# A change to a kernel

A Trainium2 kernel in Tile. Each change is traced through the code before it is run; then its result is given, and at the end why.

## The inputs

From the reference program:

~~~python
D_MODEL = 1024
BATCH = 1
SEQ = 1024
DEPTH = 1
HEAD_DIM = 64
NSA_HEADS = 8
NSA_KV = 2
NSA_REP = NSA_HEADS // NSA_KV
RWKV_HEADS = 8
NSA_WIDTH = NSA_HEADS * HEAD_DIM
RWKV_WIDTH = RWKV_HEADS * HEAD_DIM
MIX_WIDTH = NSA_WIDTH + RWKV_WIDTH
KV_WIDTH = NSA_KV * HEAD_DIM
ROPE_DIM = HEAD_DIM // 4
ROPE_THETA = 500000.0
CMP_BLOCK = 32
CMP_STRIDE = 16
CMP_HIDDEN = 256
SEL_BLOCK = 64
SEL_TOPK = 8
WINDOW = 512
Q_BLOCK = 128
DECAY_RANK = 64
ICLR_RANK = 64
RWKV_SHIFT_WIDTH = 3 * RWKV_WIDTH + DECAY_RANK + ICLR_RANK
IN_SIZES = (NSA_WIDTH, KV_WIDTH, KV_WIDTH, KV_WIDTH, KV_WIDTH, KV_WIDTH, KV_WIDTH,
            3 * NSA_HEADS, NSA_WIDTH, RWKV_SHIFT_WIDTH, RWKV_WIDTH)
IN_WIDTH = sum(IN_SIZES)
SCALE = HEAD_DIM ** -0.5
RMS_EPS = 1e-6
GN_EPS = 64e-5
NEG_INF = -1e30
FORCE_BONUS = 1e3
kernel_name = "hymba_nsa_rwkv7_hybrid"
_drawn_inputs = setup_inputs
def setup_inputs(seed: int = 0) -> dict:
    key = jax.random.key(seed)
    ks = jax.random.split(key, 24)
    f32 = jnp.float32
    def nrm(k, shape, scale):
        return jax.random.normal(k, shape, f32) * scale
    L = DEPTH
    return {
        "x": nrm(ks[0], (BATCH, SEQ, D_MODEL), 1.0),
        "norm_g": 1.0 + nrm(ks[1], (L, D_MODEL), 0.05),
        "w_in": nrm(ks[2], (L, D_MODEL, IN_WIDTH), D_MODEL ** -0.5),
        "cmp_pos_k": nrm(ks[3], (L, CMP_BLOCK, HEAD_DIM), 0.1),
        "cmp_w1_k": nrm(ks[4], (L, CMP_BLOCK * HEAD_DIM, CMP_HIDDEN), (CMP_BLOCK * HEAD_DIM) ** -0.5),
        "cmp_w2_k": nrm(ks[5], (L, CMP_HIDDEN, HEAD_DIM), CMP_HIDDEN ** -0.5),
        "cmp_pos_v": nrm(ks[6], (L, CMP_BLOCK, HEAD_DIM), 0.1),
        "cmp_w1_v": nrm(ks[7], (L, CMP_BLOCK * HEAD_DIM, CMP_HIDDEN), (CMP_BLOCK * HEAD_DIM) ** -0.5),
        "cmp_w2_v": nrm(ks[8], (L, CMP_HIDDEN, HEAD_DIM), CMP_HIDDEN ** -0.5),
        "shift_mu": jax.random.uniform(ks[9], (L, RWKV_SHIFT_WIDTH), f32),
        "decay_w0": jax.random.uniform(ks[10], (L, RWKV_WIDTH), f32, -4.0, 1.0),
        "decay_up": nrm(ks[11], (L, DECAY_RANK, RWKV_WIDTH), 0.1 * DECAY_RANK ** -0.5),
        "iclr_a0": nrm(ks[12], (L, RWKV_WIDTH), 0.5),
        "iclr_up": nrm(ks[13], (L, ICLR_RANK, RWKV_WIDTH), 0.5 * ICLR_RANK ** -0.5),
        "k_k": 0.85 + nrm(ks[14], (L, RWKV_WIDTH), 0.05),
        "k_a": 1.0 + nrm(ks[15], (L, RWKV_WIDTH), 0.05),
        "r_k": nrm(ks[16], (L, RWKV_WIDTH), 0.1),
        "gn_w": 1.0 + nrm(ks[17], (L, RWKV_WIDTH), 0.05),
        "gn_b": nrm(ks[18], (L, RWKV_WIDTH), 0.02),
        "w_out": nrm(ks[19], (L, MIX_WIDTH, D_MODEL), MIX_WIDTH ** -0.5),
        "final_g": 1.0 + nrm(ks[20], (D_MODEL,), 0.05),
    }
def setup_inputs(seed=0):
    import zlib
    import numpy as np
    out = dict(_drawn_inputs(seed))
    spreads = {}
    factors = {'cmp_pos_k': 8.0,
     'cmp_w1_k': 3.713,
     'cmp_w2_k': 3.753,
     'cmp_pos_v': 6.011,
     'decay_up': 8.0,
     'k_k': 6.378,
     'k_a': 2.952,
     'gn_w': 3.099,
     'gn_b': 7.681}
    for name, (base, spread) in spreads.items():
        noise = np.random.default_rng([zlib.crc32(name.encode()), seed]).standard_normal(out[name].shape)
        drawn = base * np.exp(spread * noise) if base else spread * noise
        out[name] = __import__('jax').numpy.asarray(drawn.astype(out[name].dtype))
    for name, factor in factors.items():
        out[name] = (out[name] * factor).astype(out[name].dtype)
    return out
~~~

## The kernel

This version passes the check below. Parts that the changes do not touch are left out, as marked.

~~~python
import math
from contextlib import ExitStack
import numpy as np
import concourse.bass as bass
import concourse.tile as tile
from concourse import mybir
from concourse.masks import make_identity
FT = mybir.dt.float32
FR = mybir.dt.float32r
BF = mybir.dt.bfloat16
I32 = mybir.dt.int32
AF = mybir.ActivationFunctionType
OP = mybir.AluOpType
AX = mybir.AxisListType
PSUM = bass.MemoryType.PSUM
DRAM = bass.MemoryType.DRAM
S = 1024
D = 1024
NEG = -1e30
C_Q, C_KC, C_VC, C_KS, C_VS, C_KW, C_VW, C_GL, C_GN, C_R = (
    0, 512, 640, 768, 896, 1024, 1152, 1280, 1304, 1816)
C_K, C_V, C_WD, C_GR = 2328, 2840, 3352, 3480
DECAY = math.exp(-0.5)
def shape_constants():
# ... lines 25 to 34 left out
    pair = np.tile(pair, (2, 1)).astype(f32)
# ... lines 36 to 61 left out
M_PAIR, M_ONES, M_CEN, M_LANE, M_END = 0, 128, 256, 384, 640
L_CM, L_IMP, L_END = 512, 1024, 1097
def trunk_kernel(ctx, tc, x, norm_g, w_in, cmp_pos_k, cmp_w1_k, cmp_w2_k, cmp_pos_v, cmp_w1_v,
# ... lines 65 to 67 left out
    V, A, G, T = nc.vector, nc.scalar, nc.gpsimd, nc.tensor
    def plain(a):
        return a.bitcast(FT) if a.dtype == FR else a
    def dma(o, i):
        return nc.sync.dma_start(plain(o), plain(i))
    def show(name, ap):
        if dbg and name in dbg:
            dma(dbg[name], ap)
    def pool(stack, name, side=None, space=None, bufs=1):
        kw = dict(name=name, bufs=bufs, reuse_waits="tile")
        if side:
            kw["side"] = side
        if space:
            kw["space"] = space
        return stack.enter_context(tc.tile_pool(**kw))
    const = ctx.enter_context(tc.tile_pool(name="const", bufs=1, side="left"))
    small = ctx.enter_context(tc.tile_pool(name="small", bufs=2, side="left"))
    dram = ctx.enter_context(tc.tile_pool(name="dram", bufs=1, space=DRAM))
# ... lines 86 to 88 left out
    def psJ(name="pj"):
        return jps.tile([128, 512], FT, tag="J", name=name, bufs=2)
    def st(dt=FT, name="st"):
        return pj.tile([128, 512], dt, tag="st", name=name, bufs=4)
    def mm(o, l, r, start=True, stop=True):
        return T.matmul(o, l, r, start=start, stop=stop)
    ident = const.tile([128, 128], FT, name="ident")
    make_identity(nc, ident)
    id2 = const.tile([128, 64], FT, name="id2")
    for e in range(2):
        G.tensor_copy(id2[e * 64:e * 64 + 64, :], ident[e * 64:e * 64 + 64, e * 64:e * 64 + 64])
    mi = pj.tile([128, M_LANE - M_ONES], FT, name="mi")
    ones2 = mi[:, 0:128]
    center = mi[:, 128:256]
    pair01 = pj.tile([128, 128], BF, name="pair01")
    rst = pj.tile([128, 512], BF, name="rst")
    G.memset(rst, 1.0)
    G.memset(rst.rearrange("p (c t) -> p c t", t=64)[:, :, 0:1], 0.0)
    cols = const.tile([128, 80], FT, name="cols")
    NP = 73
# ... lines 109 to 122 left out
    dv = const.tile([128, 13 + 4 * 4], FT, name="dv")
    def prepare_constants(prow):
        p = psJ("pcol")
        T.transpose(p[:, :NP], prow[:NP, :], ident[:NP, :NP])
        V.tensor_copy(cols[:, :NP], p[:, :NP])
        V.tensor_scalar(dv[:, 0:13], cols[:, 0:13], -1.0, 1.0, op0=OP.mult, op1=OP.add)
        V.tensor_scalar(dv[:, 13:21], cols[:, 13:21], 0.5, None, op0=OP.mult)
        V.tensor_scalar(dv[:, 21:25], cols[:, 25:29], -0.5, 1.0, op0=OP.mult, op1=OP.add)
        V.tensor_scalar(dv[:, 25:29], cols[:, 25:29], 0.5, None, op0=OP.mult)
    def mu(i):
        return cols[:, i:i + 1]
    def omm(i):
        return dv[:, i:i + 1]
    def hw0(f):
        return dv[:, 13 + f:14 + f]
    def ha0(f):
        return dv[:, 17 + f:18 + f]
    def kkc(f):
        return cols[:, 21 + f:22 + f]
    def ka1(f):
        return dv[:, 21 + f:22 + f]
    def ka2(f):
        return dv[:, 25 + f:26 + f]
    def rkc(f):
        return cols[:, 29 + f:30 + f]
    def gnw(f):
        return cols[:, 33 + f:34 + f]
    def gnb(f):
        return cols[:, 37 + f:38 + f]
    def rsqrt(pool, v, n, tag, wide=None):
        ii = pool.tile([128, n], I32, tag=tag + "i", name=tag + "i")
        y = pool.tile([128, n], FT, tag=tag + "y", name=tag + "y")
        a = pool.tile([128, n], FT, tag=tag + "a", name=tag + "a")
        V.tensor_scalar(ii, v.bitcast(I32), 1, None, op0=OP.arith_shift_right)
        if n == 1:
            hv = pool.tile([128, 1], FT, tag=tag + "h", name=tag + "h")
            V.tensor_scalar(hv, v, -0.5, None, op0=OP.mult)
        V.tensor_scalar(y.bitcast(I32), ii, -1.0, float(0x5F3759DF), op0=OP.mult, op1=OP.add)
        for i in range(3):
            if n == 1:
                V.scalar_tensor_tensor(a, y, hv, y, op0=OP.mult, op1=OP.mult)
            else:
                V.tensor_tensor(a, v, y, op=OP.mult)
                V.scalar_tensor_tensor(a, a, -0.5, y, op0=OP.mult, op1=OP.mult)
            if wide is None or i < 2:
                V.scalar_tensor_tensor(y, a, 1.5, y, op0=OP.add, op1=OP.mult)
            else:
                V.scalar_tensor_tensor(wide, a.unsqueeze(2).to_broadcast([128, n, 64]), 1.5,
                                       y.unsqueeze(2).to_broadcast([128, n, 64]),
                                       op0=OP.add, op1=OP.mult)
        return y
    dQ = dram.tile([512, S], FT, name="dQ")
    dU = dram.tile([128, 3, 512], FR, name="dU")
    dG = dram.tile([2, 40, S], FR, name="dG")
    dQH = dram.tile([512, S], FR, name="dQH")
    dQL = dram.tile([512, S], FR, name="dQL")
    dKHa, dKLa = dram.tile([256, S], FR, name="dKHa"), dram.tile([256, S], FR, name="dKLa")
    dKFa = dram.tile([256, S], FT, name="dKFa")
    dKH, dKL, dKF = ([t[b * 128:b * 128 + 128, :] for b in range(2)] for t in (dKHa, dKLa, dKFa))
    dKC = [dram.tile([128, S], FT, name=f"dKC{b}") for b in range(2)]
    dV = dram.tile([2, S, 128], FT, name="dV")
    dSG = dram.tile([4, 128, S], FT, name="dSG")
    dS = [dram.tile([128, 512], FT, name=f"dS{n}") for n in range(8)]
    dY = dram.tile([4, 128, S], FT, name="dY")
    dM = [dram.tile([4, 128, S], FT, name=f"dM{i}") for i in range(3)]
    dSR = dram.tile([4, 128, S], FT, name="dSR")
    hh = [pj.tile([128, 8, 512], FR, name=f"hh{i}") for i in range(2)]
    hl = [pj.tile([128, 8, 512], FR, name=f"hl{i}") for i in range(2)]
    wv = w_in.rearrange("l (k p) c -> p (l k) c", p=128)
    gt = const.tile([128, 8, 24], FT, name="gt")
    def start_stage():
        sp = pool(start_stack, "start", "right")
        sps = pool(start_stack, "startps", "right", PSUM)
        gb = sp.tile([128, D], FT, name="gb")
        xr = x.rearrange("b (n p) d -> (b n) p d", p=128)
        xts = [sp.tile([128, D], FT, name=f"x{t}") for t in range(8)]
        for c in (slice(0, 512), slice(512, D)):
            dma(xts[0][:, c], xr[0][:, c])
        dma(gb, norm_g.to_broadcast([128, D]))
        wh, wl = [], []
        raws = []
        for q in range(4):
            dma(xts[q + 1], xr[q + 1])
            raw = sp.tile([128, 2, 280], FT, name=f"vr{q}")
            for src, n, dst in ((C_VS, 128, 0), (C_VW, 152, 128)):
                dma(raw[:, :, dst:dst + n], wv[:, 2 * q:2 * q + 2, src:src + n])
            raws.append(raw)
        for t in range(5, 8):
            dma(xts[t], xr[t])
        prow = sp.tile([80, 128], FT, name="prow")
        ups = [sp.tile([128, 512], FT, name=f"up{i}") for i in range(2)]
        pair = sp.tile([128, 128], FT, name="pair")
        load_constants(prow, ups, pair)
        for raw in raws:
            h_ = sp.tile([128, 2, 280], FR, tag="vh", name="vh", bufs=4)
            l_ = sp.tile([128, 2, 280], FR, tag="vl", name="vl", bufs=4)
            A.activation(h_, raw, AF.Copy)
            G.tensor_tensor(l_, raw, h_.bitcast(FT), op=OP.subtract)
            for j in range(2):
                wh.append(h_[:, j, :])
                wl.append(l_[:, j, :])
        for t in range(8):
            xt = xts[t]
            h = sp.tile([128, D], FT, tag="h", name="h", bufs=3)
            ss = small.tile([128, 2], FT, tag="ss", name="ss", bufs=3)
            vv = small.tile([128, 1], FT, tag="vv", name="vv", bufs=3)
            parts = (slice(0, 512), slice(512, D)) if t == 0 else (slice(0, D),)
            for j, c in enumerate(parts):
                A.activation(h[:, c], xt[:, c], AF.Square, accum_out=ss[:, j:j + 1])
            V.tensor_scalar(vv, ss[:, 0:1], 1.0 / D, 1e-6, op0=OP.mult, op1=OP.add)
            if t == 0:
                V.scalar_tensor_tensor(vv, ss[:, 1:2], 1.0 / D, vv, op0=OP.mult, op1=OP.add)
            rs = rsqrt(small, vv, 1, "rs")
            for c in parts:
                V.scalar_tensor_tensor(h[:, c], xt[:, c], rs, gb[:, c], op0=OP.mult, op1=OP.mult)
            half, o = t // 4, slice((t % 4) * 128, (t % 4) * 128 + 128)
            p = sps.tile([128, 1024], FT, tag="ht", name="ht", bufs=2)
            for k in range(8):
                T.transpose(p[:, k * 128:(k + 1) * 128], h[:, k * 128:(k + 1) * 128], ident)
            pv = p.rearrange("p (k t) -> p k t", t=128)
            A.activation(hh[half][:, :, o], pv, AF.Copy)
            V.tensor_tensor(hl[half][:, :, o], pv, hh[half][:, :, o].bitcast(FT), op=OP.subtract)
        for t in range(8):
            half, o = t // 4, slice((t % 4) * 128, (t % 4) * 128 + 128)
            if t == 5:
                prepare_constants(prow)
                G.tensor_copy(pair01, pair)
            p = psJ("pv")
            for k in range(8):
                a, b = hh[half][:, k, o], hl[half][:, k, o]
                mm(p[:, :280], a, wh[k], start=(k == 0), stop=False)
                mm(p[:, :280], b, wh[k], start=False, stop=False)
                mm(p[:, :280], a, wl[k], start=False, stop=(k == 7))
            vs_ = st()
            A.activation(vs_[:, 0:256], p[:, 0:256], AF.Copy)
            dma(dV[:, t * 128:t * 128 + 128, :].rearrange("b t c -> t b c"),
                vs_[:, 0:256].rearrange("p (b c) -> p b c", b=2))
            A.activation(gt[:, t, :], p[:, 256:280], AF.Tanh, scale=0.5)
        V.tensor_scalar(gt, gt, 0.5, 0.5, op0=OP.mult, op1=OP.add)
        up = sp.tile([128, 3, 512], FR, name="up")
        for i in range(2):
            A.activation(up[:, i, :], ups[i], AF.Copy)
            r = slice(i * 64, i * 64 + 64)
            G.tensor_tensor(up[r, 2, :], ups[i][r], up[r, i, :].bitcast(FT), op=OP.subtract)
        dma(dU, up)
        ar_ = sp.tile([40, 2, S], FT, name="augr")
        dma(ar_, aug.rearrange("b p t -> p b t"))
        ag = sp.tile([40, 2, S], FR, name="aug")
        A.activation(ag, ar_, AF.Copy)
        dma(dG.rearrange("b p t -> p b t"), ag)
    def behind(later, earlier):
        if earlier is not None:
            tc.add_manual_dep(later.ins, earlier.ins.name,
                              mybir.DependencyInfo(mybir.DependencyClass.Sync,
                                                   mybir.DependencyReason.DATA), reason="buffer")
        return later
    class Group:
        def __init__(self, name, pieces, use):
            self.name, self.pieces, self.use, self.w = name, pieces, use, []
        def fetch(self, q, after=None):
            ks = slice(4 * q, 4 * q + 4)
            self.raw = pj.tile([128, 4, 128], FT, tag="wr", name=self.name + "r", bufs=1)
            for src, n, dst in self.pieces:
                behind(dma(self.raw[:, :, dst:dst + n], wv[:, ks, src:src + n]), after)
        def split(self, after=None):
            wh = pj.tile([128, 4, 128], FR, tag="wh", name=self.name + "h", bufs=3)
            wl = pj.tile([128, 4, 128], FR, tag="wl", name=self.name + "l", bufs=3)
            behind(A.activation(wh, self.raw, AF.Copy), after)
            self.w.append((wh, wl))
            return behind(V.tensor_tensor(wl, self.raw, wh.bitcast(FT), op=OP.subtract), after)
        def run(self):
            for half in range(2):
                p = psJ("p_" + self.name)
                for k in range(8):
                    wh, wl = (t[:, k % 4, :] for t in self.w[k // 4])
                    a, b = hh[half][:, k, :], hl[half][:, k, :]
                    yield mm(p, wh, a, start=(k == 0), stop=False)
                    yield mm(p, wl, a, start=False, stop=False)
                    ins = mm(p, wh, b, start=False, stop=(k == 7))
                    if k == 7:
                        self.use(p, half)
                    yield ins
    class Filler:
        def __init__(self, groups):
            self.groups, self.at, self.gen, self.i, self.cut = groups, -1, None, 0, None
        def weights(self, ins):
            if self.at + 1 == len(self.groups):
                return
            g = self.groups[self.at + 1]
            if self.i == 2:
                g.fetch(0, self.cut)
            elif self.i == 22:
                g.fetch(1, g.split(ins))
            elif self.i == 40:
                self.cut = g.split(ins)
        def step(self, n):
            while n and self.at < len(self.groups):
                if self.gen is None:
                    self.at += 1
                    if self.at == len(self.groups):
                        return
                    if self.at == 0:
                        for q in range(2):
                            self.groups[0].fetch(q)
                            self.cut = self.groups[0].split()
                    self.gen, self.i = self.groups[self.at].run(), 0
                try:
                    self.weights(next(self.gen))
                    self.i += 1
                    n -= 1
                except StopIteration:
                    self.gen = None
        def through(self, name):
            last = [g.name for g in self.groups].index(name)
            while self.at < last or (self.at == last and self.gen is not None):
                self.step(1)
    def shifted(i, outs):
        last = []
        def use(p, half):
            mt = pj.tile([128, 513], FT, tag="mt", name="mt", bufs=1)
            if half == 0:
                G.memset(mt[:, 0:1], 0.0)
            else:
                G.tensor_copy(mt[:, 0:1], last[0])
            A.activation(mt[:, 1:513], p, AF.Copy, scale=mu(i))
            if half == 0:
                last.append(small.tile([128, 1], FT, tag="last", name="last"))
                G.tensor_copy(last[0], mt[:, 512:513])
            V.scalar_tensor_tensor(outs[half], p, omm(i), mt[:, 0:512], op0=OP.mult, op1=OP.add)
        return use
    wS = pj.tile([128, S], FR, name="wS")
    aS = pj.tile([128, S], FR, name="aS")
    up_f = {}
    state = [None]
    HP = [slice(0, 64), slice(64, 128)]
    OP_ = [slice(64, 128), slice(0, 64)]
    def r2(name, bufs, shape=(128, 512), dt=FT):
        return rw.tile(list(shape), dt, tag=name, name=name, bufs=bufs)
    def e2(name, bufs, shape=(128, 512)):
        return re.tile(list(shape), FT, tag=name, name=name, bufs=bufs)
    def s2t():
        return e2("s2", 5)
    def psb1(tag, bufs=1):
        return lambda name: rps.tile([128, 512], FT, tag=tag, name=name, bufs=bufs)
    psE, psB, psN, psC, psY = psb1("E"), psb1("B", 2), psb1("N"), psb1("C"), psb1("Y")
    def v3(t, n=64):
        return t.rearrange("p (c t) -> p c t", t=n)
    FI = (slice(0, 256), slice(256, 512))
    def wkv_load(n, which=(0, 1, 2)):
        fp, qd = n // 4, n % 4
        ts_ = slice(qd * 256, qd * 256 + 256)
        rkv = U.setdefault(n, dict(rkv=[None] * 3))["rkv"]
        for i in which:
            rkv[i] = e2("mix" + "rkv"[i], 2)
            dma(rkv[i].rearrange("p (f t) -> p f t", f=2),
                dM[i].rearrange("f p t -> p f t")[:, 2 * fp:2 * fp + 2, ts_])
        if qd == 0 and 0 in which:
            up_f[fp] = rw.tile([128, 3, 256], FR, tag="up", name="up", bufs=1)
            dma(up_f[fp], dU[:, :, fp * 256:fp * 256 + 256])
    def wkv_elementwise(n):
        fp, qd = n // 4, n % 4
        r, k, _ = U[n]["rkv"]
        hs = slice(qd * 256, qd * 256 + 256)
        up = up_f[fp]
        sq = s2t()
        for fi in range(2):
            A.activation(sq[:, FI[fi]], k[:, FI[fi]], AF.Square, scale=kkc(2 * fp + fi))
        p = psE("pss")
        for c in range(4):
            mm(p[:, 2 * c:2 * c + 2], sq[:, c * 128:(c + 1) * 128], mi[:, 0:128:64])
        ss = small.tile([128, 8], FT, tag="kss", name="kss")
        V.tensor_scalar(ss, p[:, :8], 1e-24, None, op0=OP.max)
        yield
        rn = s2t()
        rsqrt(small, ss, 8, "krs", v3(rn))
        yield
        p = psE("pw")
        for fi in range(2):
            fs = slice(fi * 128, fi * 128 + 128)
            mm(p[:, FI[fi]], up[:, 0, fs], wS[:, hs], stop=False)
            mm(p[:, FI[fi]], up[0:64, 2, fs], wS[0:64, hs], start=False)
        cum = s2t()
        for fi in range(2):
            A.activation(cum[:, FI[fi]], p[:, FI[fi]], AF.Tanh, bias=hw0(2 * fp + fi), scale=0.5)
        V.tensor_scalar(cum, cum, -0.5 * DECAY, -0.5 * DECAY, op0=OP.mult, op1=OP.add)
        V.tensor_tensor_scan(cum, rst, cum, 0.0, op0=OP.mult, op1=OP.add)
        yield
        P = s2t()
        A.activation(P, cum, AF.Exp)
        iP = s2t()
        A.activation(iP, cum, AF.Exp, scale=-1.0)
        p = psE("pa_")
        for fi in range(2):
            fs = slice(fi * 128, fi * 128 + 128)
            mm(p[:, FI[fi]], up[:, 1, fs], aS[:, hs], stop=False)
            mm(p[:, FI[fi]], up[64:128, 2, fs], aS[64:128, hs], start=False)
        th = s2t()
        for fi in range(2):
            A.activation(th[:, FI[fi]], p[:, FI[fi]], AF.Tanh, bias=ha0(2 * fp + fi), scale=0.5)
        yield
        pn = psE("pn")
        for c in range(4):
            T.transpose(pn[:, c * 128:(c + 1) * 128], rn[:, c * 128:(c + 1) * 128], ident)
        kkn = s2t()
        for fi in range(2):
            V.scalar_tensor_tensor(kkn[:, FI[fi]], k[:, FI[fi]], kkc(2 * fp + fi), pn[:, FI[fi]],
                                   op0=OP.mult, op1=OP.mult)
# ... lines 430 to 447 left out
        PC = small.tile([128, 8], FT, tag="PC", name="PC", bufs=4)
# ... lines 449 to 461 left out
    def wkv_products(n):
# ... lines 463 to 466 left out
        dA = dram.tile([2, 2, 8, 32, 32], FT, tag="dA", name="dA", bufs=2)
        dT = dram.tile([2, 2, 8, 32, 32], FT, tag="dT", name="dT", bufs=2)
# ... lines 469 to 569 left out
    def wkv_chain(n):
# ... lines 571 to 573 left out
        py = psY("py")
        pairs = [(fi, e) for fi in range(2) for e in range(2)]
        for c in range(4):
            pc = psC("pc")
            pv = pc[:, 0:384].rearrange("p (f w) -> p f w", w=192)
            z = small.tile([128, 2, 64], FT, tag="z", name="z", bufs=1)
# ... lines 580 to 608 left out
            if c == 3:
                if n < 7:
                    sq, y = r2("nq", 1), r2("ny", 1)
                else:
                    sq = st(name="nsq")
                    y = pj.tile([128, 513], FT, tag="mt", name="ny7", bufs=1)[:, 0:512]
# ... lines 615 to 619 left out
    def wkv_norm(n):
# ... lines 621 to 626 left out
        vv = small.tile([128, 8], FT, tag="yss", name="yss")
# ... lines 628 to 647 left out
        yield
    def silu2(dst):
        def use(p, half):
            o = st(name="silu")
            A.activation(o, p, AF.Tanh, scale=0.5)
            V.scalar_tensor_tensor(o, o, 1.0, p, op0=OP.add, op1=OP.mult)
            dma(dst[:, half * 512:half * 512 + 512], o)
        return use
    def split_out(scale, dfull, dh, dl, rows0):
        def use(p, half):
            hs = slice(half * 512, half * 512 + 512)
            a, ah, al = st(FT, "spa"), st(FR, "sph"), st(FR, "spl")
            A.activation(a, p, AF.Copy, scale=scale)
            A.activation(ah, a, AF.Copy)
            V.tensor_tensor(al, a, ah.bitcast(FT), op=OP.subtract)
            dma(dfull[rows0:rows0 + 128, hs], a)
            dma(dh[rows0:rows0 + 128, hs], ah)
            dma(dl[rows0:rows0 + 128, hs], al)
        return use
    def rotate():
        ct, sn = c4([128, S], FT, "ropc"), c4([128, S], FT, "rops")
        sets = []
        for src, dh, dl in ((dQ, dQH, dQL), (dKFa, dKHa, dKLa)):
            v = src.rearrange("(h d) t -> h d t", d=64)
            n = v.shape[0] * 8
            a, w = c4([128, S], FT, "ropa"), c4([128, S], FT, "ropw")
# ... lines 674 to 676 left out
            for hf in range(2):
                rows = slice(hf * 64, hf * 64 + n)
                dma(a[rows], v[:, hf * 8:hf * 8 + 8, :])
                dma(w[rows], v[:, 8 - hf * 8:16 - hf * 8, :])
            sets.append((slice(0, 64 + n), n, a, w, dh, dl))
        for i, tb in enumerate((ct, sn)):
            for hf in range(2):
# ... lines 684 to 700 left out
    def compress(b, w1, w2):
        kc = []
        for g in range(2):
            k2 = c4([128, S], FT, "kc2")
            dma(k2[0:64, :], dKC[b][g * 64:g * 64 + 64, :])
            dma(k2[64:128, 0:1023], dKC[b][g * 64:g * 64 + 64, 1:1024])
            kc.append(k2.rearrange("p (b s) -> p s b", s=16))
        w1v = w1.rearrange("l (u p) c -> p (l u) c", p=128)
        w2t = cp.tile([128, 2, 64], FT, tag="w2", name="w2", bufs=1)
        dma(w2t, w2.rearrange("l (n p) d -> p (l n) d", p=128))
        s2 = cp.tile([128, 2, 126], FT, tag="cs2", name="cs2", bufs=1)
        def load(q):
            wt = c4([128, 4, 256], FT, "w1")
            dma(wt, w1v[:, q * 4:q * 4 + 4, :])
            return wt
        def pick(q):
            xt = cp.tile([128, 4, 2, 63], FT, tag="xc", name="xc", bufs=1)
            uh, o = q // 2, (q % 2) * 8
            pos = cols[:, 41 + 16 * b + 4 * q:45 + 16 * b + 4 * q]
            for g, en in enumerate((V, G)):
                en.tensor_tensor(xt[:, :, g, :], kc[g][:, o:o + 8:2, uh:uh + 63],
                                 pos.unsqueeze(2).to_broadcast([128, 4, 63]), op=OP.add)
            return xt
# ... lines 724 to 763 left out
    def load_keys(b):
        k1 = ka.tile([128, 2, S], FR, name=f"k1{b}")
        dma(k1[0:64], dKH[b].rearrange("(g d) t -> d g t", d=64))
        G.tensor_copy(k1[64:128], k1[0:64].bitcast(FT))
        k2 = ka.tile([104, 2, S], FR, name=f"k2{b}")
        dma(k2[0:64], dKL[b].rearrange("(g d) t -> d g t", d=64))
        dma(k2[64:104], dG[b].unsqueeze(1).to_broadcast([40, 2, S]))
        for g in range(2):
            K1[b, g], K2[b, g] = k1[:, g, :], k2[:, g, :]
    def load_values(b):
        t = ka.tile([128, 8, 128], FT, name=f"vt{b}")
        dma(t, dV[b].rearrange("(n p) c -> p n c", p=128))
        vt.append(t)
    def load_queries(i, n):
        L = {"n": n}
        qs = slice(i * 128, i * 128 + 128)
        hv = dQH.rearrange("(h d) t -> d h t", d=64)[:, :, qs]
        lv = dQL.rearrange("(h d) t -> d h t", d=64)[:, :, qs]
        L["qt"] = h2("qt", 1, (128, 4, 128))
        dma(L["qt"], dQ.rearrange("(r p) t -> p r t", p=128)[:, :, qs])
        L["q1"] = aq.tile([128, 8, 128], FR, tag="q1", name="q1", bufs=2)
        dma(L["q1"][0:64], hv)
        dma(L["q1"][64:128], lv)
        for b in range(2):
            L["q2", b] = aq.tile([104, 8, 128], FR, tag="q2", name="q2", bufs=3)
            if n == 0:
                G.tensor_copy(L["q2", b][0:64], L["q1"][0:64].bitcast(FT))
            else:
                dma(L["q2", b][0:64], hv)
        return L
    def compressed(i, L):
# ... lines 795 to 800 left out
        m8 = sm.tile([128, 8], FT, tag="m8", name="m8")
        s8 = p.rearrange("p (h c) -> p h c", c=64)
        V.tensor_reduce(m8, s8, axis=AX.X, op=OP.max)
        pe = h2("pc", 2, (128, 8, 64))
        V.tensor_tensor(pe, s8, m8.unsqueeze(2).to_broadcast([128, 8, 64]), op=OP.subtract)
        A.activation(pe, pe, AF.Exp)
        z8 = sm.tile([128, 8], FT, tag="z8", name="z8")
# ... lines 808 to 811 left out
        gv = gt[:, i, :].rearrange("p (h b) -> p h b", b=3)[:, :, 0]
        pw = h2("pc", 2, (128, 4, 2, 64))
        if i >= 4:
            V.tensor_tensor(pe, pe, z8.unsqueeze(2).to_broadcast([128, 8, 64]), op=OP.mult)
            sp = sm.tile([128, 2, 68], FT, tag="sp", name="sp")
# ... lines 817 to 821 left out
            im = sm.tile([128, 2, 16], FT, tag="im", name="im")
            hf_ = sm.tile([128, 2, 16], FT, tag="imh", name="imh")
# ... lines 824 to 829 left out
            for g in range(2):
                t8 = sm.tile([128, 8], FT, tag="t8", name="t8")
                V.max(t8, im[:, g, :])
                sl = sm.tile([128, 16], FT, tag="sl", name="sl")
# ... lines 834 to 837 left out
        else:
            pg = sm.tile([128, 8], FT, tag="pg", name="pg")
# ... lines 840 to 846 left out
        yield
        pct = h2("pc", 2)
        A.activation(pct, p, AF.Copy)
        p = psM("poc")
        for g in range(2):
            gs = slice(g * 64, g * 64 + 64)
            mm(p[gs, :], vc[gs, :], pct[gs, :])
        L["oc"] = h2("oc", 2)
        A.activation(L["oc"], p, AF.Copy)
        show(f"oc{i}", L["oc"])
        yield
    def span(i, b):
        return 0 if b == 0 else max(0, i - 4)
    def row_max(i, b, L):
        k0 = span(i, b)
        nk = i + 1 - k0
        edge = b == 1 and i >= 4
        lo = k0 + 1 if edge else k0
        q1 = L["q1"]
        bm = sm.tile([128, 8, 16], FT, tag="bm", name="bm")
        for g in range(2):
            for kt, mask in ((i, TRI),) + (((k0, EDGE),) if edge else ()):
                p = psS("pd")
                mm(p, identb, maskb[:, mask:mask + 1, :].to_broadcast([128, 4, 128]), stop=False)
                for r in range(4):
                    mm(p[:, r * 128:(r + 1) * 128], q1[:, g * 4 + r, :],
                       K1[b, g][:, kt * 128:(kt + 1) * 128], start=False, stop=(r == 3))
                j = 2 * (kt - k0)
                V.tensor_reduce(bm[:, g * 4:g * 4 + 4, j:j + 2],
                                p.rearrange("p (r b c) -> p r b c", b=2, c=64), axis=AX.X, op=OP.max)
                yield
        for c0 in range(lo, i, 4):
            w = min(4, i - c0)
            n = 4 // w
            for h0 in range(0, 8, n):
                p = psS("ps")
                for h in range(h0, h0 + n):
                    mm(p[:, (h - h0) * w * 128:(h - h0 + 1) * w * 128], q1[:, h, :],
                       K1[b, h // 4][:, c0 * 128:(c0 + w) * 128])
                j = 2 * (c0 - k0)
                V.tensor_reduce(bm[:, h0:h0 + n, j:j + 2 * w],
                                p[:, :n * w * 128].rearrange("p (h b c) -> p h b c", h=n, c=64),
                                axis=AX.X, op=OP.max)
                yield
        nm = nmt[b][L["n"] % 2]
        if b == 0 and i < 4:
            G.memset(nm[:, 64:96], 0.0)
        if b == 0 and i >= 4:
            for g in range(2):
                v = bm[:, g * 4:g * 4 + 4, :2 * nk]
                V.tensor_tensor(v, v, nm[:, 64 + 16 * g:64 + 16 * g + 2 * nk].unsqueeze(1)
                                .to_broadcast([128, 4, 2 * nk]), op=OP.add)
        V.tensor_reduce(nm[:, 96:104], bm[:, :, :2 * nk], axis=AX.X, op=OP.max, negate=True)
        p = psM("pnm")
        T.transpose(p[:104, :128], nm, ident)
        V.tensor_tensor(L["q2", b][64:104], p[64:104, None, :128].to_broadcast([40, 8, 128]),
                        rowsel[64:104, :].unsqueeze(2).to_broadcast([40, 8, 128]), op=OP.mult)
        yield
    def row_max_pieces(i, b):
        k0 = span(i, b)
        edge = b == 1 and i >= 4
        n = 4 if edge else 2
        for c0 in range(k0 + 1 if edge else k0, i, 4):
            n += 8 // (4 // min(4, i - c0))
        return n + 1
    class Branch:
        def __init__(self, i, b, L):
            self.i, self.b, self.L = i, b, L
            self.k0 = span(i, b)
            self.nk = i + 1 - self.k0
            self.pr, self.acc, self.po = {}, None, None
        def scores(self, kt):
            i, b, L = self.i, self.b, self.L
            w = slice((self.k0 + kt) * 128, (self.k0 + kt + 1) * 128)
            mask = TRI_T if kt == self.nk - 1 else EDGE_T if b == 1 and i >= 4 and kt == 0 else None
            pr = self.pr[kt] = h2("prob", 3, (128, 1024))
            for g in range(2):
                gh = slice(g * 4, g * 4 + 4)
# ... lines 925 to 946 left out
        def finish(self):
            i, b, L = self.i, self.b, self.L
            zz = sm.tile([128, 2, 4], FT, tag="zz", name="zz")
# ... lines 950 to 956 left out
            rr = sm.tile([128, 4, 2], FT, tag="rr", name="rr")
# ... lines 958 to 985 left out
    def load_w_out():
        wn = w_out.rearrange("l (n x) c -> (l n) x c", x=512)
        for half in range(2):
            hs = slice(half * 512, half * 512 + 512)
            for k in (4, 5, 6, 7, 0, 1, 2, 3):
                raw = f4([128, D], FT, "wor")[:, 0:512]
                if k < 4:
                    for g in range(2):
                        r0 = g * 256 + k * 64
                        behind(dma(raw[g * 64:g * 64 + 64, :], wn[0, r0:r0 + 64, hs]), last_exp[0])
                else:
                    behind(dma(raw, wn[1, (k - 4) * 128:(k - 3) * 128, hs]), last_exp[0])
                if half == 0:
                    wo_h[k], wo_l[k] = w4([128, D], FR, "woh"), w4([128, D], FR, "wol")
                A.activation(wo_h[k][:, hs], raw, AF.Copy)
                G.tensor_tensor(wo_l[k][:, hs], raw, wo_h[k][:, hs].bitcast(FT), op=OP.subtract)
                yield
    xr = x.rearrange("b (n p) d -> (b n) p d", p=128)
    orr = out.rearrange("b (n p) d -> (b n) p d", p=128)
    mix = {}
    def split_mix(i, k0, src):
        mh, ml = mix[i]
        A.activation(mh[:, k0:k0 + 4, :], src, AF.Copy)
        V.tensor_tensor(ml[:, k0:k0 + 4, :], src, mh[:, k0:k0 + 4, :].bitcast(FT), op=OP.subtract)
    def mix_rwkv(i):
        qs = slice(i * 128, i * 128 + 128)
        mix[i] = [at.tile([128, 8, 128], FR, tag=n, name=n, bufs=2) for n in ("mh", "ml")]
        yr, sr = a2("yr", 1, (128, 4, 128)), a2("sg", 2, (128, 4, 128))
        dma(yr, dY.rearrange("f p t -> p f t")[:, :, qs])
        dma(sr, dSR.rearrange("f p t -> p f t")[:, :, qs])
        G.tensor_tensor(yr, yr, sr, op=OP.mult)
        A.activation(yr, yr, AF.Copy, scale=0.5)
        split_mix(i, 4, yr)
    def output(i, tags=(0, 0)):
# ... lines 1020 to 1022 left out
        ss = sm.tile([128, 2], FT, tag="oss", name="oss")
# ... lines 1024 to 1037 left out
        vv = sm.tile([128, 1], FT, tag="ovv", name="ovv")
# ... lines 1039 to 1053 left out
    def g_rkv(f, i):
        ts = [None, None]
        sh = shifted(i * 4 + f, ts)
        def use(p, half):
            t = ts[half] = st(name="mix")
            sh(p, half)
            dma(dM[i][f, :, half * 512:half * 512 + 512], t)
        return Group("rkv"[i] + str(f), [((C_R, C_K, C_V)[i] + f * 128, 128, 0)], use)
# ... lines 1062 to 1064 left out
        def use(p, half):
            t = ts[half] = st()
            sh(p, half)
            hs = slice(half * 512, half * 512 + 512)
            lo = st(FR)
            A.activation(t[0:64], t[0:64], AF.Tanh)
            for r, o, d in ((HP[0], HP[1], wS), (HP[1], HP[0], aS)):
                A.activation(d[r, hs], t[r], AF.Copy)
                V.tensor_tensor(lo[r], t[r], d[r, hs].bitcast(FT), op=OP.subtract)
                dma(d[o, hs], lo[r])
        return Group("wda", [(C_WD, 128, 0)], use)
    def g_gr(f):
        return Group(f"gr{f}", [(C_GR + f * 128, 128, 0)], silu2(dSR[f]))
    def g_kc(b):
        def use(p, half):
            a = st(name="kca")
            A.activation(a, p, AF.Copy)
            dma(dKC[b][:, half * 512:half * 512 + 512], a)
        return Group(f"kc{b}", [((C_KC, C_VC)[b], 128, 0)], use)
    def g_k(b):
        return Group(("ks", "kw")[b], [((C_KS, C_KW)[b], 128, 0)], split_out(1.0, dKF[b], dKH[b], dKL[b], 0))
    def g_q(r):
        return Group(f"q{r}", [(C_Q + r * 128, 128, 0)], split_out(0.125, dQ, dQH, dQL, r * 128))
    def g_gn(r):
        return Group(f"gn{r}", [(C_GN + r * 64, 64, 0), (C_GN + 256 + r * 64, 64, 64)], silu2(dSG[r]))
    groups = ([g_wda()] + [g_rkv(f, i) for f in range(4) for i in range(3)] + [g_kc(0), g_kc(1)]
              + [g_k(0), g_k(1)] + [g_q(r) for r in range(4)] + [g_gn(r) for r in range(4)]
              + [g_gr(r) for r in range(4)])
    groups = {g.name: g for g in groups}
    filler = Filler([groups[n] for n in
                     ("wda k0 k1 r0 r1 v0 v1 r2 k2 r3 k3 v2 v3 kc0 kc1 ks kw q0 q1 q2 q3 "
                      "gn1 gn0 gn2 gn3 gr0 gr1 gr2 gr3").split()])
    U = {}
    gate = {}
    def piece(gen):
        with ExitStack() as s_:
            s_.enter_context(tc.high_priority(offset=100000))
            for ins in gate.values():
                s_.enter_context(tc.issue_after(ins.ins))
            return next(gen, None)
    def whole(gen):
        with tc.high_priority(offset=100000):
            for _ in gen:
                pass
    def weave(n, sides, quota):
        chain = wkv_chain(n)
        for j in range(12):
            with tc.high_priority(offset=200000):
                next(chain)
            filler.step(quota // 2)
            for gen in sides.get(j, ()):
                piece(gen)
            filler.step(quota - quota // 2)
        whole(chain)
    TRI, EDGE, TRI_T, EDGE_T = range(4)
    maskb = const.tile([128, 4, 128], BF, name="maskb")
    cmb = const.tile([128, 8, 64], BF, name="cmb")
    kcD = const.tile([128, 2, 2, 64], FT, name="kcD")
    vc = const.tile([128, 64], FT, name="vc")
    cmp_stack = ExitStack()
    def c4(shape, dt, name):
        return cp.tile(shape, dt, tag="c4", name=name, bufs=6)
    def load_masks():
        for h, (m, src) in enumerate(((maskb.rearrange("p a b -> p (a b)"), 0),
                                      (cmb.rearrange("p a b -> p (a b)"), L_CM))):
            lc = st(name="lc")
            dma(lc, late[:, src:src + 512])
            G.tensor_copy(m, lc)
    def open_keys():
        nonlocal cp
        elem_stack.close()
        cp = pool(cmp_stack, "cp", "right")
    cp = None
    filler.through("r1")
    for n in range(2):
        wkv_load(n, (0, 1))
    elem = wkv_elementwise(0)
    for _ in range(7):
        piece(elem)
    whole(wkv_products(0))
    filler.through("v1")
    for n in range(2):
        wkv_load(n, (2,))
    whole(elem)
    whole(wkv_values(0))
    filler.through("r2")
    whole(wkv_elementwise(1))
    filler.through("k2")
    prod = wkv_products(1)
    whole(prod)
    filler.through("r3")
    whole(wkv_inverse(0))
    filler.through("k3")
    load_masks()
    E = mybir.EngineType
    with tc.manual_schedule(engines={E.PE, E.Pool}):
        keys = []
        nxt_elem = wkv_load(2) or wkv_elementwise(2)
        def call(f):
            f()
            yield
        for n in range(8):
            sides = {}
            def side(gen, *steps):
                for j in steps:
                    sides.setdefault(j, []).append(gen)
            elem = nxt_elem
            if n < 7:
                side(wkv_values(n + 1), 0, 1)
                inv = wkv_inverse(n + 1)
            if n < 6:
                side(elem, *((0, 1, 2, 3, 3, 4, 5, 8) if n == 0 else (0, 1, 2, 3, 4, 5, 8)))
            if 0 < n < 7:
                side(prod, 0, 1, 2, 3, 4, 5)
            if n > 0:
                side(wkv_norm(n - 1), 0, 2, 4)
            if n < 6:
                prod = wkv_products(n + 2)
                side(prod, 6, 7, 7, 10, 11)
            if n < 5:
                def ahead(n=n):
                    if n == 1:
                        filler.through("v3")
                    wkv_load(n + 3)
                nxt_elem = wkv_elementwise(n + 3)
                side(call(ahead), 2)
                side(nxt_elem, 11)
            if n < 7:
                side(inv, 9, 10, 11)
            if n == 6:
                side(call(open_keys), 1)
                def begin(gen):
                    keys.append(gen)
                    next(gen)
                def nxt(k, *steps):
                    for j in steps:
                        side(call(lambda: next(keys[k])), j)
                side(call(lambda: (filler.through("q3"), begin(rotate()))), 1)
                nxt(0, 6, 7, 8, 9)
                side(call(lambda: begin(compress(0, cmp_w1_k, cmp_w2_k))), 9)
            if n == 7:
                nxt(1, 0, 1, 2, 3, 4, 5)
                side(call(lambda: begin(compress(1, cmp_w1_v, cmp_w2_v))), 3)
                nxt(2, 6, 7, 8, 9, 10, 11)
            weave(n, sides, (7, 7, 7, 8, 8, 8, 7, 7)[n])
        for g in keys:
            assert next(g, None) is None
        norm = wkv_norm(7)
        next(norm)
        next(norm)
    cmp_stack.close()
    rwkv_stack.close()
    ka = pool(ctx, "ka", "right")
    sm = pool(ctx, "sm", "right", bufs=2)
    ps = pool(ctx, "ps2", "right", PSUM)
    def psb(tag, bufs):
        return lambda name: ps.tile([128, 512], FT, tag=tag, name=name, bufs=bufs)
    psT, psS, psM = psb("T", 2), psb("S", 2), psb("M", 2)
    PEQ = {mybir.EngineType.PE}
    nmt = [[ka.tile([128, 104], FT, name=f"nm{b}{j}") for j in range(2)] for b in range(2)]
    for b in range(2):
        for j in range(2):
            G.memset(nmt[b][j][:, 0:96], 0.0)
    identb = ka.tile([128, 128], BF, name="identb")
    V.tensor_copy(identb, ident)
    ones64 = ka.tile([128, 64], FT, name="ones64")
    G.memset(ones64, 1.0)
    keep = ka.tile([128, L_END - L_IMP], FT, name="keep")
    impb, row31, rowsel = keep[:, 0:64], keep[:, 64:65], keep[:, 65:73]
    aq_stack = ExitStack()
    aq = pool(aq_stack, "aq", "right")
    def h2(name, bufs, shape=(128, 512)):
        return aq.tile(list(shape), FT, tag=name, name=name, bufs=bufs)
    TILES = (1, 5, 4, 3, 6, 2, 7, 0)
    with tc.manual_schedule(engines=PEQ):
        L = load_queries(TILES[0], 0)
        dma(keep, late[:, L_IMP:])
        load_keys(0)
        load_keys(1)
        L1 = load_queries(TILES[1], 1)
        comp, rm0, rm1 = compressed(TILES[0], L), row_max(TILES[0], 0, L), row_max(TILES[0], 1, L)
        com1 = compressed(TILES[1], L1)
        filler.step(26)
        for gen, n in ((norm, 10), (comp, 10), (rm0, 5), (rm0, 5), (comp, 5), (rm0, 5), (rm0, 5),
                       (comp, 5), (rm1, 5), (com1, 5), (rm1, 5), (rm1, 5), (rm1, 5), (rm0, 8),
                       (com1, 5), (rm1, 5), (com1, 10)):
            next(gen)
            filler.step(n)
            if gen is comp and n == 5 and not vt:
                load_values(0)
                load_values(1)
        for gen in (norm, comp, rm0, rm1, com1):
            assert next(gen, None) is None
        filler.through("gr3")
    proj_stack.close()
    at = pool(ctx, "at", "left")
    pso = pool(ctx, "pso", "left", PSUM)
    def psO(name):
        return pso.tile([128, 512], FT, tag="O", name=name, bufs=1)
    def psP(name):
        return pso.tile([128, 512], FT, tag="P", name=name, bufs=1)
    def a2(name, bufs, shape=(128, 512)):
        return at.tile(list(shape), FT, tag=name, name=name, bufs=bufs)
    def f4(shape, dt, name):
        return at.tile(shape, dt, tag="f4", name=name, bufs=2)
    def w4(shape, dt, name):
        return at.tile(shape, dt, tag="w4", name=name, bufs=16)
    fg = a2("fg", 1, (128, D))
    dma(fg, final_g.unsqueeze(0).to_broadcast([128, D]))
    outs = [output(i, (0, n > 5)) for n, i in enumerate(TILES)]
    class Side:
        def __init__(self):
            self.pieces = []
        def add(self, gen, n, start=0.0, stop=1.0):
            for k in range(n):
                self.pieces.append((start + (stop - start) * (k + 0.5) / n, len(self.pieces), gen))
        def at(self, gen, steps, nk):
            for k in steps:
                self.pieces.append((min(0.95, k / nk), len(self.pieces), gen))
        def emit(self, upto):
            self.pieces.sort(key=lambda x: x[:2])
            while self.pieces and self.pieces[0][0] <= upto:
                next(self.pieces.pop(0)[2], None)
    late_values = []
    def run(br, side):
        for kt in range(br.nk):
            br.scores(kt)
            late_values.append((br, kt))
            side.emit((kt + 0.6) / br.nk)
            if len(late_values) > 1:
                u, k = late_values.pop(0)
                u.values(k)
            side.emit((kt + 1) / br.nk)
    before = None
    wout = load_w_out()
    with tc.manual_schedule(engines=PEQ):
        for n, i in enumerate(TILES):
            if n == 7:
                L1 = None
            elif n:
                j = TILES[n + 1]
                L1 = load_queries(j, n + 1)
            else:
                j = TILES[1]
            for b in range(2):
                side = Side()
                br = Branch(i, b, L)
                if before is not None:
                    side.at(before.finish(), (1.2, 1.6, 3.0) if br.nk > 1 else (0.61, 0.61, 0.95), br.nk)
                if b == 0:
                    if n:
                        side.add(row_max(i, 1, L), row_max_pieces(i, 1), 0.0, 0.8)
                    if 0 < n < 7:
                        side.add(compressed(j, L1), 3, 0.0, 0.9)
                elif n < 7:
                    side.add(row_max(j, 0, L1), row_max_pieces(j, 0), 0.0, 0.8)
                if (n, b) in ((0, 1), (1, 0), (1, 1), (2, 0)):
                    side.add(wout, (2 if n == 0 else 4 if n == 1 else 6), 0.0, 0.8)
                if n > 1:
                    side.add(outs[n - 2], 8, 0.0 if br.nk > 1 else 0.3)
                if b == 0 and n:
                    mix_rwkv(TILES[n - 1])
                if b == 1 and n == 7:
                    mix_rwkv(i)
                run(br, side)
                before = br
            L = L1
        u, k = late_values.pop(0)
        u.values(k)
        fin = before.finish()
        for m, o in enumerate(outs[6:]):
            for k, _ in enumerate(o):
                if m == 0 and k in (4, 6, 12):
                    next(fin)
    aq_stack.close()
_INS = ['x', 'norm_g', 'w_in', 'cmp_pos_k', 'cmp_w1_k', 'cmp_w2_k', 'cmp_pos_v', 'cmp_w1_v',
        'cmp_w2_v', 'shift_mu', 'decay_w0', 'decay_up', 'iclr_a0', 'iclr_up', 'k_k', 'k_a', 'r_k',
        'gn_w', 'gn_b', 'w_out', 'final_g']
_CONST = ['rope', 'misc', 'late', 'aug']
_OUTS = [((1, 1024, 1024), 'float32')]
def kernel(**inputs):
    import concourse.bacc as _bacc
    from concourse.bass_utils import run_bass_kernel_spmd as _run
    nc = _bacc.Bacc("TRN2", target_bir_lowering=False, num_devices=1)
    arrays, args = {}, []
    given = {**{n: inputs[n] for n in _INS}, **shape_constants()}
    for name in _INS + _CONST:
        a = np.ascontiguousarray(given[name])
        arrays[f"in_{name}_dram"] = a
        args.append(nc.dram_tensor(f"in_{name}_dram", a.shape, mybir.dt.from_np(a.dtype),
                                   kind="ExternalInput").ap())
    for i, (shape, dtype) in enumerate(_OUTS):
        dt = mybir.dt.from_np(np.dtype(dtype))
        args.append(nc.dram_tensor(f"out_{i}_dram", shape, dt, kind="ExternalOutput").ap())
    with tile.TileContext(nc, schedule_with_timeline_sim=True) as tc:
        with ExitStack() as ctx:
            trunk_kernel(ctx, tc, *args)
    r = _run(nc, [arrays], core_ids=[0])
    return r.results[0]["out_0_dram"]
~~~

## The check

Each version is built for the chip and then run in the instruction-level simulator with its race detector on. The run must end, and the outputs must be finite and agree with the reference within bounds. A version can fail by a data race, a semaphore race, a deadlock, NaN or inf, wrong values, a read of memory that it has not written, or a refusal by the build. The simulator fills memory that was never written with NaN and refuses most reads of bytes that still belong to an earlier tile. Tile gives a tile its slot at its first write; tiles of one tag take their slots in the order in which the code first writes them, while other ready work may be reordered; a deadlock over slots is found when the kernel is built.

## Change 1, to the kernel above

~~~diff
--- before.py
+++ after.py
@@ -279,7 +279,17 @@
     class Group:
         def __init__(self, name, pieces, use):
             self.name, self.pieces, self.use, self.w = name, pieces, use, []
+            self.early = []
+        def fetch_all(self, place):
+            for q in range(2):
+                t = place[:, q * 512:(q + 1) * 512].rearrange("p (k c) -> p k c", c=128)
+                for src, n, dst in self.pieces:
+                    dma(t[:, :, dst:dst + n], wv[:, 4 * q:4 * q + 4, src:src + n])
+                self.early.append(t)
         def fetch(self, q, after=None):
+            if self.early:
+                self.raw = self.early[q]
+                return
             ks = slice(4 * q, 4 * q + 4)
             self.raw = pj.tile([128, 4, 128], FT, tag="wr", name=self.name + "r", bufs=1)
             for src, n, dst in self.pieces:
@@ -1237,23 +1247,25 @@
         return aq.tile(list(shape), FT, tag=name, name=name, bufs=bufs)
     TILES = (1, 5, 4, 3, 6, 2, 7, 0)
     with tc.manual_schedule(engines=PEQ):
+        for name in ("gr2", "gr3"):
+            groups[name].fetch_all(h2("prob", 3, (128, 1024)))
         L = load_queries(TILES[0], 0)
         dma(keep, late[:, L_IMP:])
         load_keys(0)
         load_keys(1)
         L1 = load_queries(TILES[1], 1)
         comp, rm0, rm1 = compressed(TILES[0], L), row_max(TILES[0], 0, L), row_max(TILES[0], 1, L)
-        com1 = compressed(TILES[1], L1)
+        com1, rm2 = compressed(TILES[1], L1), row_max(TILES[1], 0, L1)
         filler.step(26)
         for gen, n in ((norm, 10), (comp, 10), (rm0, 5), (rm0, 5), (comp, 5), (rm0, 5), (rm0, 5),
                        (comp, 5), (rm1, 5), (com1, 5), (rm1, 5), (rm1, 5), (rm1, 5), (rm0, 8),
-                       (com1, 5), (rm1, 5), (com1, 10)):
+                       (com1, 4), (rm1, 4), (com1, 4)) + ((rm2, 3),) * 11:
             next(gen)
             filler.step(n)
             if gen is comp and n == 5 and not vt:
                 load_values(0)
                 load_values(1)
-        for gen in (norm, comp, rm0, rm1, com1):
+        for gen in (norm, comp, rm0, rm1, com1, rm2):
             assert next(gen, None) is None
         filler.through("gr3")
     proj_stack.close()
@@ -1316,7 +1328,7 @@
                         side.add(row_max(i, 1, L), row_max_pieces(i, 1), 0.0, 0.8)
                     if 0 < n < 7:
                         side.add(compressed(j, L1), 3, 0.0, 0.9)
-                elif n < 7:
+                elif 0 < n < 7:
                     side.add(row_max(j, 0, L1), row_max_pieces(j, 0), 0.0, 0.8)
                 if (n, b) in ((0, 1), (1, 0), (1, 1), (2, 0)):
                     side.add(wout, (2 if n == 0 else 4 if n == 1 else 6), 0.0, 0.8)
~~~

### Trace

1. The diff, in order.
 - `Group.__init__`: a new list `self.early`.
 - `fetch_all(place)`: two DMAs for one-piece groups, `wv` rows 0..3 and 4..7 of k into columns 0..511 and 512..1023 of a [128, 1024] tile.
 - `fetch`: returns `self.early[q]` when `early` is filled. No "wr" tile, and `after` is not used.
 - Before `load_queries`: gr2 and gr3 fetched into two tiles of tag "prob" (bufs=3, FT).
 - New generator `rm2 = row_max(TILES[1], 0, L1)`.
 - Step list: tail becomes `(com1, 4), (rm1, 4), (com1, 4)` and then `((rm2, 3),) * 11`. The closing assert loop gains rm2.
 - Main loop: `elif n < 7` becomes `elif 0 < n < 7`, so (n=0, b=1) adds no `row_max(j, 0, L1)`.

2. Shapes in `fetch_all`. `place[:, q*512:(q+1)*512]` is 512 floats, viewed as 4 x 128. `g_gr` has one piece, `(C_GR + f * 128, 128, 0)`, so `t[:, :, 0:128]` is filled whole. C_GR = 3480, and gr3 ends at 3480 + 512 = 3992. IN_WIDTH is 512 + 768 + 24 + 512 + 1664 + 512 = 3992, so the read ends exactly at the last column. In bounds.

3. Could gr2 have been partly fetched before `early` exists? Each group yields 2 * 8 * 3 = 48 matmuls. Eleven groups end with k3. `weave` then steps 12 * (7+7+7+8+8+8+7+7) = 12 * 59 = 708. From v2 on that is 14 whole groups (672, through gn3) and 36 of gr0. The two `through` calls inside add nothing: by n=1, j=2 the count is past 96, and by n=6, j=1 it is past the 480 that q3 needs. gr1 was fetched by `self.i == 2` and `22` of gr0, in the old way. gr2 is first fetched at i == 2 of gr1, inside `filler.step(26)` (12 finish gr0, 14 go into gr1), which stands after `fetch_all`. The timing holds.

4. Does `g.fetch(1, g.split(ins))` split the right half? The argument is evaluated first, so `split` reads `self.raw = early[0]`, and the fetch then moves raw to `early[1]`. At i == 40 the second split reads that. Reads are of tile views, so Tile tracks the DMA write before each read. The dropped `behind(..., after)` protected timing of the "wr" slot; these bytes are in another tile and nothing overwrites them until "prob" is recycled.

5. Can "prob" deadlock? Two of three slots are taken. Their last readers are the splits of gr2 and gr3, driven to the end by `filler.through("gr3")`, which is traced before any `Branch.scores`. A third slot is free for the first scores tile, and later ones wait on splits already issued. No cycle appears. Pool totals depend on left-out lines, but the two tiles have the tag, `bufs` and size that "prob" already has in `scores`, so they add nothing to them.

6. Filler total. Left: 864 - 708 = 156. New steps: 26 + 75 + 8 + 12 + 33 = 154, then `through("gr3")` does the last 2. The filler is consistent.

7. How many pieces has rm2? TILES[1] = 5, b = 0, so k0 = 0, nk = 6, edge False, lo = 0.
 - Mask loop: g = 0, 1 with kt = 5 only, 2 yields.
 - c0 = 0: w = 4, n = 1, h0 = 0..7, 8 yields.
 - c0 = 4: w = 1, n = 4, h0 = 0, 4, 2 yields.
 - Tail with the selection add, the negated max, the transpose and the write to `q2`, 1 yield.
 The sum is 13. `row_max_pieces(5, 0)` agrees: 2 + 8 + 2 + 1 = 13.

8. The same count on the existing entries: rm0 with i = 1 has 2 + 2 + 1 = 5 pieces and the list names it 5 times; rm1 has 5 and is named 5 times. So the convention is one entry per piece, and rm2 is named 11 times for 13.

9. Does the assert catch or supply the rest? `assert next(gen, None) is None`: every `yield` in `row_max` is bare and gives None, so the test is true for an unfinished generator too. For rm2 this call runs piece 12, the scores of h0 = 4 at c0 = 4, and stops at its yield. Piece 13 is not run, and no error is raised at build by this line.

10. Is piece 13 issued elsewhere? The n = 0, b = 1 side that used to carry all 13 is off through `elif 0 < n < 7`. At n = 1 the loop adds `row_max(i, 1, L)` for b = 0, which writes `L["q2", 1]`, and at b = 1 `row_max(j, 0, L1)` with j = TILES[2] = 4 and a new L1. rm2 is not named again. So for tile 5, branch 0, nothing executes `V.tensor_tensor(L["q2", b][64:104], ...)`.

11. Who else writes those bytes? `load_queries(5, 1)` writes `dma(L["q2", b][0:64], hv)` for n = 1; rows 64..103 have only the missing instruction as writer. Tag "q2" has three buffers; first writes are L's b=0, L's b=1, then L1's b=0, so this tile takes the third, fresh slot. No earlier q2 tile left valid values there. The slot lies in pool `aq`, opened on the right after `cmp_stack` and `rwkv_stack` closed, so its bytes are either leftovers of an earlier tile or never written.

12. Is it read? The body of `scores` is left out in part, so its matmuls are not quoted. The printed facts are that q2 has 104 rows, that `K2` has 104 rows with `dG` in 64..103, and that rows 64..103 carry the negated row maximum and selection into the branch, their sole purpose. At n = 1, b = 0, `Branch(5, 0, L)` uses this L. The read of unwritten rows follows on every schedule.

13. Other places, briefly. `bm` has two buffers in `sm`: rm2 begins after rm0's and rm1's last pieces, so no third is live. psS and psM rotate two banks each under Tile's tracking. com1's three pieces precede rm2, so the selection columns are in `nmt[0][1]` in time, though the missing tail would be their reader.

14. Weighing. The fetch into "prob" holds up. The certain fault is the thirteenth piece of rm2 that is not issued, leaving rows 64..103 of tile 5's q2 without a writer. The first symptom expected is the simulator refusing that read as stale or unwritten bytes. The forecast is a read of memory not written.

Verdict before the run: it reads memory that it has not written, or goes out of bounds (chance of passing: 3 in 100).

### Result

The version read memory that it had not written, or went out of bounds.

~~~text
RuntimeError: Attempt to read data for sbuf tensor q2_6525 (id: 801) accessed memory that's potentially conflicting with
  - ar_5181 (line 370, 
~~~

## Trying a fix

Steps 7 to 11 found it: `q2_6525` is likely tile 5's branch-0 `q2`, whose rows 64..103 lack `rm2`'s thirteenth piece. The cut message gives line 370 to `ar_5181`, an earlier tile on those bytes. The list must name `rm2` thirteen times.

~~~diff
--- before.py
+++ after.py
@@ -1260,5 +1260,5 @@
         for gen, n in ((norm, 10), (comp, 10), (rm0, 5), (rm0, 5), (comp, 5), (rm0, 5), (rm0, 5),
                        (comp, 5), (rm1, 5), (com1, 5), (rm1, 5), (rm1, 5), (rm1, 5), (rm0, 8),
-                       (com1, 4), (rm1, 4), (com1, 4)) + ((rm2, 3),) * 11:
+                       (com1, 4), (rm1, 4), (com1, 4)) + ((rm2, 3),) * 13:
             next(gen)
             filler.step(n)
~~~

Thirteen entries reach the write of `L["q2", b][64:104]`, and the assert then ends the generator. Filler demand becomes 26 + 95 + 39 = 160 against 156 left; `step` returns once the groups are exhausted, and `through("gr3")` then does nothing. This `q2` tile has its slot since its first write, in `load_queries`, so the added write needs no further slot. The remaining risk is a fault around the early "prob" tiles that the refused read hid. Chance of passing: 88 in 100.

The patched version passed the check.

The run shows that thirteen entries suffice; it was not run on a chip. "The list must name `rm2` thirteen times" is too strict: after twelve entries the call inside the closing assert would run the thirteenth piece. The patch cures the fault and gives up no part of the change. "156 left" is false: 155 are, as `through("k3")` also runs v2's first matmul, so the fillers end in the twelfth `rm2` entry. Which instruction read `q2` stays inferred, as `scores` is partly left out. The blind `assert next(gen, None) is None` remains to mend.

## Why change 1 failed

The rule is from the code: a generator's work exists only as far as it is advanced, so each `yield` needs its `next`, and one more call must run whatever follows the last. Before the change, `side.add(row_max(j, 0, L1), row_max_pieces(j, 0), ...)` took the count from the arguments.

A chip would be harmed too: by the code, no instruction writes the row maxima and selection terms, so scores would take leftover bytes (not run).

The trace in hindsight. The forecast was right, by the true cause. Steps 7 to 10 decided it.

Step 1 is false in "returns `self.early[q]`": `fetch` sets `self.raw` to that view and returns None, which is how step 4 reads it. The verdict does not rest on it.

Step 3 is false in "36 of gr0" and "12 finish gr0, 14 go into gr1". On StopIteration `step(1)` still has n = 1, so `through("k3")` also runs the first matmul of v2. That gives 709 - 672 = 37 of gr0, then 11 and 15.

Step 6 is false in "Left: 864 - 708 = 156" and "does the last 2": 155 are left, and 154 steps leave 1. Neither affects the verdict.

Step 12 inferred the read, as `scores` is partly left out; the message confirms a q2 read. The result settles step 11's doubt: the bytes were an earlier tile's leftovers. The pass of the patched version bears out step 14's view that the fetch into "prob" holds up.

To carry over. When a hand-written list advances a generator, count its yields for the actual arguments and check that its last piece is issued. An `assert next(gen, None) is None` does not show that a generator has ended when the generator yields None; the call only runs one more piece.
